# A change to a kernel

A Trainium2 kernel in Tile for eight cores. Each change is traced through the code before it is run; then its result is given, and at the end why.

## The inputs

From the reference program:

~~~python
D_MODEL = 2048
BATCH = 1
SEQ = 512
DEPTH = 1
PLE_DIM = 256
HEAD_DIM = 128
ATTN_HEADS = 8
RET_HEADS = 8
ATTN_WIDTH = ATTN_HEADS * HEAD_DIM
RET_WIDTH = RET_HEADS * HEAD_DIM
MIX_WIDTH = ATTN_WIDTH + RET_WIDTH
IN_COLS = 3 * ATTN_WIDTH + 4 * RET_WIDTH
D_FF = -(-(8 * D_MODEL) // (3 * 256)) * 256
MOBA_BLOCK = 256
MOBA_TOPK = 3
MOBA_Q_CHUNK = 32
RET_CHUNK = 128
ROPE_THETA = 10000.0
RMS_EPS = 1e-6
NEG_INF = -1e30
kernel_name = "hymba_moba_retnet_hybrid_layer"
_drawn_inputs = setup_float32
def setup_float32(seed: int = 0) -> dict:
    key = jax.random.key(0)
    ks = jax.random.split(key, 20)
    f32 = jnp.float32
    nrm = lambda k, shape, fan: jax.random.normal(k, shape, f32) * (fan ** -0.5)
    gain = lambda k, shape: 1.0 + 0.05 * jax.random.normal(k, shape, f32)
    return {
        "x": jax.random.normal(ks[0], (BATCH, SEQ, D_MODEL), f32),
        "p": jax.random.normal(ks[1], (DEPTH, BATCH, SEQ, PLE_DIM), f32),
        "g_mix": gain(ks[2], (DEPTH, D_MODEL)),
        "w_in": nrm(ks[3], (DEPTH, D_MODEL, IN_COLS), D_MODEL),
        "q_norm": gain(ks[4], (DEPTH, HEAD_DIM)),
        "k_norm": gain(ks[5], (DEPTH, HEAD_DIM)),
        "g_ret": gain(ks[6], (DEPTH, RET_WIDTH)),
        "w_o": nrm(ks[7], (DEPTH, MIX_WIDTH, D_MODEL), MIX_WIDTH),
        "g_ffn": gain(ks[8], (DEPTH, D_MODEL)),
        "w_gate": nrm(ks[9], (DEPTH, D_MODEL, D_FF), D_MODEL),
        "w_up": nrm(ks[10], (DEPTH, D_MODEL, D_FF), D_MODEL),
        "w_down": nrm(ks[11], (DEPTH, D_FF, D_MODEL), D_FF),
        "g_ple": gain(ks[12], (DEPTH, D_MODEL)),
        "w_ple_gate": nrm(ks[13], (DEPTH, D_MODEL, D_MODEL), D_MODEL),
        "b_ple_gate": 0.01 * jax.random.normal(ks[14], (DEPTH, D_MODEL), f32),
        "w_ple_proj": nrm(ks[15], (DEPTH, PLE_DIM, D_MODEL), PLE_DIM),
    }
def setup_float32(seed=0):
    import zlib
    import numpy as np
    out = dict(_drawn_inputs(seed))
    spreads = {}
    factors = {'q_norm': 8.0, 'k_norm': 8.0, 'g_ret': 2.746, 'g_ple': 23.881, 'b_ple_gate': 200.0}
    for name, (base, spread) in spreads.items():
        noise = np.random.default_rng([zlib.crc32(name.encode()), seed]).standard_normal(out[name].shape)
        drawn = base * np.exp(spread * noise) if base else spread * noise
        out[name] = __import__('jax').numpy.asarray(drawn.astype(out[name].dtype))
    for name, factor in factors.items():
        out[name] = (out[name] * factor).astype(out[name].dtype)
    return out
def setup_inputs():
    return {k: jnp.asarray(v).astype(jnp.bfloat16) for k, v in setup_float32(0).items()}
~~~

## The kernel

This version passes the check below.

~~~python
import numpy as np
from concourse import bass, mybir
GROUPS = [list(range(8))]
ALL = ("core_a", "core_b", "hbm")
BF = mybir.dt.bfloat16
F32 = mybir.dt.float32
ACT = mybir.ActivationFunctionType
ALU = mybir.AluOpType
AXX = mybir.AxisListType.X
P = 128
NT = 4
EPS = 1e-6
NEG = -1e30
def input_shard_spec():
    return {
        "x": (None, None, ALL),
        "g_mix": (None, ALL),
        "w_o": (None, None, ALL),
        "w_gate": (None, None, ALL),
        "w_up": (None, None, ALL),
        "w_down": (None, ALL, None),
        "w_ple_gate": (None, None, ALL),
        "w_ple_proj": (None, None, ALL),
        "g_ffn": (None, ALL),
        "g_ple": (None, ALL),
        "b_ple_gate": (None, ALL),
        "g_ret": (None, ALL),
    }
def _rope_tables():
    pos = np.arange(512, dtype=np.float32)
    fa = np.power(np.float32(10000.0), -np.arange(0, 128, 2, dtype=np.float32) / np.float32(128))
    fr = np.power(np.float32(10000.0), -np.linspace(0.0, 1.0, 64, dtype=np.float32))
    out = []
    for f in (fa, fr):
        ang = (pos[:, None] * f[None, :].astype(np.float32)).astype(np.float32)
        out += [np.cos(ang), np.sin(ang), -np.sin(ang)]
    tab = np.stack(out, axis=1).astype(np.float32)
    return np.ascontiguousarray(tab.reshape(NT, P, 6 * 64).transpose(1, 0, 2).reshape(P, -1))
def _decay_tables():
    h = np.arange(8, dtype=np.float32)
    lg = np.log(1.0 - np.power(2.0, -5.0 - h)).astype(np.float64)
    m = np.arange(P)[:, None]
    c = np.arange(P)[None, :]
    tab = np.zeros((8, P, NT, P), np.float64)
    for j in range(NT):
        rel = (c - m + P * (3 - j)).astype(np.float64)
        for i in range(8):
            tab[i, :, j, :] = np.where(rel >= 0, np.exp(lg[i] * np.maximum(rel, 0.0)), 0.0)
    return np.ascontiguousarray((tab * 128.0**-0.5).astype(np.float32).reshape(8 * P, NT * P))
def _consts():
    q = np.arange(P)
    mask = np.where(q[None, :] > q[:, None], np.float32(NEG), np.float32(0.0))
    return np.concatenate([np.eye(P, dtype=np.float32), mask], axis=1).astype(mybir.dt.np(BF))
def kernel(tc, ins, outs):
    nc = tc.nc
    v, s, pe, sp = nc.vector, nc.scalar, nc.tensor, nc.sync
    out = outs[0][0]
    x = ins["x"][0]
    rope_d = nc.inline_tensor(_rope_tables(), name="rope_tab")
    decay_d = nc.inline_tensor(_decay_tables(), name="decay_tab")
    const_d = nc.inline_tensor(_consts(), name="const_tab")
    from contextlib import ExitStack
    with ExitStack() as es:
        wp = es.enter_context(tc.sbuf_pool(name="weights", bufs=1))
        wsh = es.enter_context(tc.sbuf_pool(name="wshared", bufs=16))
        cp = es.enter_context(tc.sbuf_pool(name="consts", bufs=1))
        w1 = es.enter_context(tc.sbuf_pool(name="work1", bufs=1))
        wk = es.enter_context(tc.sbuf_pool(name="work", bufs=2))
        bg = es.enter_context(tc.sbuf_pool(name="big", bufs=10))
        ps = es.enter_context(tc.psum_pool(name="psum", bufs=8))
        def big(shape, dt=BF):
            return bg.tile(shape, dt, name="big", tag="big")
        def bank(dt=F32):
            return ps.tile([P, 512 if dt == F32 else 1024], dt, name="bank", tag="bank")
        order = [("x", 0), ("x", 2), ("mix", 0), ("x1", 0), ("mix", 1), ("x1", 1), ("rs", 0),
                 ("mix", 2), ("x2", 0), ("x1", 2), ("rs", 1), ("mix", 3), ("o", 0), ("x2", 1), ("x1", 3), ("rs", 2),
                 ("o", 1), ("x2", 2), ("aa", 0), ("aa", 1), ("x2", 3), ("o", 2), ("o", 3)]
        opened = []
        def open_next():
            kind, t = order[0]
            if kind == "rs":
                return
            dst = [big([P, 8, {"o": 256, "mix": 256, "aa": 128}.get(kind, 258)]) for _ in range(2 if kind == "x" else 1)]
            cm = tc.collective(replica_groups=GROUPS, shared_outs=[d_[:] for d_ in dst], sems=1)
            opened.append((cm, cm.__enter__(), dst))
        def gather(kind, t, *srcs):
            assert order.pop(0) == (kind, t)
            cm, cc, dst = opened.pop()
            (recv,) = cc.sems
            how = {"rearrange": "R p S f -> S p R f"} if kind == "aa" else {"repeat": "R p f -> S p R f"}
            inc = sum(cc.remote_dma_broadcast_einops(d_[:], src, remote_sem=recv, **how) for d_, src in zip(dst, srcs))
            cc.wait_inc(recv, inc, acquire=[d_[:] for d_ in dst])
            cm.__exit__(None, None, None)
            if order:
                open_next()
            return dst if len(dst) > 1 else dst[0]
        def reduce_scatter(t, dst, src):
            assert order.pop(0) == ("rs", t)
            with tc.collective(replica_groups=GROUPS, shared_outs=[dst], shared_ins=[src], sems=1) as cc:
                (recv,) = cc.sems
                inc = cc.remote_dma_broadcast_einops(dst, src, remote_sem=recv, reduce="R p S n -> S p n", op=ALU.add)
                cc.wait_inc(recv, inc, acquire=[dst], acquire_for_writing=[src])
            open_next()
        xown = cp.tile([P, NT, 256], BF, name="xown")
        sp.dma_start(out=xown[:], in_=x.rearrange("(t p) c -> p t c", p=P))
        cst = cp.tile([P, 2, P], BF, name="cst")
        s.dma_start(out=cst[:].rearrange("p a b -> p (a b)"), in_=const_d[:, :])
        gv = cp.tile([8, P], BF, name="gv")
        gvm = cp.tile([2, P], BF, name="gvm")
        s.dma_start(out=gvm[:], in_=ins["g_mix"][0].rearrange("(k p) -> k p", p=P))
        warm_in = cp.tile([P, 1], F32, name="warm_in")
        v.memset(warm_in[:], 0.0)
        s.activation(warm_in[:], warm_in[:], ACT.Square)
        qkg = cp.tile([P, 2, P], BF, name="qkg")
        bple = cp.tile([P, 256], BF, name="bple")
        win = [wsh.tile([P, 7, P], BF, name="wsh", tag="wsh") for k in range(16)]
        wv = ins["w_in"][0].rearrange("(k p) (s c) -> k p s c", p=P, s=7)
        pid = sp.partition_id()
        win_dma = []
        SYNC = mybir.DependencyInfo(mybir.DependencyClass.Sync, mybir.DependencyReason.DATA)
        for k in range(16):
            i = sp.dma_start(out=win[k][:], in_=wv[k, :, :, bass.ds(pid * P, P)])
            i = getattr(i, "ins", i)
            if k >= 3:
                tc.add_manual_dep(i, win_dma[k - 3].name, SYNC, reason="pace the bulk loads")
            win_dma.append(i)
            if k == 8:
                for r, n in enumerate(("g_ffn", "g_ple")):
                    sp.dma_start(out=gv[2 * r : 2 * r + 2, :], in_=ins[n][0].rearrange("(k p) -> k p", p=P))
                sp.dma_start(out=gv[4:5, :], in_=ins["g_ret"][:, :])
                sp.dma_start(out=qkg[:, 0, :], in_=ins["q_norm"][0].partition_broadcast(P))
                sp.dma_start(out=qkg[:, 1, :], in_=ins["k_norm"][0].partition_broadcast(P))
                sp.dma_start(out=bple[:], in_=ins["b_ple_gate"][0].partition_broadcast(P))
        rope = cp.tile([P, NT, 2, 3, 64], F32, name="rope")
        rope2 = rope[:].rearrange("p t a b f -> p (t a b f)")
        sp.dma_start(out=rope2[:, 0:384], in_=rope_d[:, 0:384])
        decay = cp.tile([P, NT, P], F32, name="decay")
        sp.dma_start(out=decay[:].rearrange("p a c -> p (a c)"), in_=decay_d[bass.ds(pid * P, P), :])
        sp.dma_start(out=rope2[:, 384:1536], in_=rope_d[:, 384:1536])
        paced = []
        def load(dst, src):
            i = sp.dma_start(out=dst, in_=src)
            i = getattr(i, "ins", i)
            if len(paced) >= 5:
                tc.add_manual_dep(i, paced[-5].name, SYNC,
                                  reason="pace the bulk loads")
            paced.append(i)
        wo = [wp.tile([P, 4, 256], BF, name=f"wo{i}") for i in range(4)]
        wov = ins["w_o"][0].rearrange("(k p) c -> p k c", p=P)
        for i in range(4):
            load(wo[i][:], wov[:, 4 * i : 4 * i + 4, :])
        wgu = [wp.tile([P, 2, 704], BF, name=f"wgu{k}") for k in range(16)]
        for a, n in enumerate(("w_gate", "w_up")):
            for k in range(16):
                load(wgu[k][:, a, :], ins[n][0][k * P : (k + 1) * P, :])
        wtl = [wp.tile([P, P], BF, name=f"wtl{k}") for k in range(16)]
        def build_tail():
            for k in range(16):
                nc.gpsimd.tensor_copy(wtl[k][:].rearrange("p (a b) -> p a b", a=2), wgu[k][:, :, 640:704])
        wd = {}
        wd5 = [wp.tile([P, 1024], BF, name=f"wd5_{g}") for g in range(2)]
        for g in range(2):
            nc.gpsimd.memset(wd5[g][64:128, :], 0.0)
        def load_late():
            for k in range(6):
                n = P if k < 5 else 64
                for g in range(2):
                    w = wd5[g] if k == 5 else wsh.tile([P, 1024], BF, name="wsh", tag="wsh")
                    wd[k, g] = w
                    load(w[0:n, :], ins["w_down"][0][k * P : k * P + n, g * 1024 : (g + 1) * 1024])
            for i in range(4):
                w = wsh.tile([P, 4, 256], BF, name="wsh", tag="wsh")
                wpg.append(w)
                load(w[:], wpv[:, 4 * i : 4 * i + 4, :])
            load(pin[:], ins["p"][0, 0].rearrange("(t p) c -> p t c", p=P))
            load(wpj[:], ins["w_ple_proj"][0].rearrange("(k p) c -> p k c", p=P))
        pin = cp.tile([P, NT, 256], BF, name="pin")
        wpj = wp.tile([P, 2, 256], BF, name="wpj")
        wpg = []
        wpv = ins["w_ple_gate"][0].rearrange("(k p) c -> p k c", p=P)
        idb = cst[:, 0, :]
        msk = cst[:, 1, :]
        mcol = cp.tile([P, 1], BF, name="mcol")
        v.memset(mcol[:], 1.0 / 2048.0)
        onb = cp.tile([P, P], BF, name="onb")
        v.memset(onb[:], 1.0)
        gT = cp.tile([P, 7], F32, name="gT")
        gmix, gffn, gple, gret = gT[:, 0:2], gT[:, 2:4], gT[:, 4:6], gT[:, 6:7]
        def gains(lo, n, src):
            gp = bank(BF)
            pe.transpose(gp[:, 0:n], src[0:n, :], idb[0:n, 0:n])
            v.tensor_copy(gT[:, lo : lo + n], gp[:, 0:n])
        gains(0, 2, gvm)
        idf = cp.tile([P, P], F32, name="idf")
        ms = cp.tile([P, NT], F32, name="ms")
        rx = cp.tile([P, NT], F32, name="rx")
        rxd = cp.tile([P, NT], F32, name="rxd")
        rxh = cp.tile([P, NT], F32, name="rxh")
        hT = {}
        I32 = mybir.dt.int32
        def rsqrt(o, i):
            n = i.shape[1]
            h = wk.tile([P, 4], F32, name="nwh")
            y = wk.tile([P, 4], F32, name="nwy")
            y2 = wk.tile([P, 4], F32, name="nwz")
            for c in range(n):
                cc = slice(c, c + 1)
                v.tensor_scalar(h[:, cc], i[:, cc], EPS, -0.5, ALU.add, ALU.mult)
            for c in range(n):
                cc = slice(c, c + 1)
                v.tensor_scalar(y[:, cc].bitcast(I32), h[:, cc].bitcast(I32), 1, -1, ALU.logical_shift_right, ALU.bitwise_xor)
            for c in range(n):
                cc = slice(c, c + 1)
                v.tensor_scalar(y[:, cc].bitcast(I32), y[:, cc].bitcast(I32), float(0x9EF759E0), None, ALU.add)
            for it in range(2):
                for c in range(n):
                    cc = slice(c, c + 1)
                    v.scalar_tensor_tensor(y2[:, cc], y[:, cc], h[:, cc], y[:, cc], ALU.mult, ALU.mult)
                for c in range(n):
                    cc = slice(c, c + 1)
                    v.scalar_tensor_tensor((o if it == 1 else y)[:, cc], y2[:, cc], 1.5, y[:, cc], ALU.add, ALU.mult)
        def stage_x(t0, after=None):
            pays = []
            for t in (t0, t0 + 1):
                pay = wk.tile([P, 258], BF, name="pay0")
                jk = wk.tile([P, 256], BF, name="jk0")
                tp = bank(BF)
                for b in range(2):
                    pe.transpose(tp[:, b * P : (b + 1) * P], xown[:, t, b * P : (b + 1) * P], idb)
                s.activation(jk[:], xown[:, t, :], ACT.Square, scale=2048.0**-0.5, accum_out=ms[:, t : t + 1])
                for b in range(2):
                    v.tensor_scalar(pay[:, b * P : (b + 1) * P], tp[:, b * P : (b + 1) * P], gmix[:, b : b + 1], None, ALU.mult)
                pays.append(pay)
            for t, pay in zip((t0, t0 + 1), pays):
                i = v.tensor_copy(pay[:, 256:257], ms[:, t : t + 1])
                if after is not None:
                    tc.add_manual_dep(getattr(i, "ins", i), after.name, SYNC, reason="this exchange behind the loads that come first")
                v.tensor_tensor(pay[:, 257:258], ms[:, t : t + 1], pay[:, 256:257], ALU.subtract)
            hT[t0], hT[t0 + 1] = gather("x", t0, *[pay[:] for pay in pays])
        def stat_x(t):
            m = wk.tile([P, 1], F32, name="mx")
            v.tensor_reduce(m[:], hT[t][:, :, 256:258], mybir.AxisListType.XY, ALU.add)
            rsqrt(rx[:, t : t + 1], m[:])
            v.tensor_scalar(rxd[:, t : t + 1], rx[:, t : t + 1], 128.0**-0.5, None, ALU.mult)
            v.tensor_scalar(rxh[:, t : t + 1], rx[:, t : t + 1], 0.5, None, ALU.mult)
        za, zb = {}, {}
        def stage_a(ts):
            for t in ts:
                za[t], zb[t] = bank(), bank()
            for k in range(16):
                st, sp_ = k == 0, k == 15
                for t in ts:
                    w = win[k]
                    hk = hT[t][:, k // 2, (k % 2) * P : (k % 2 + 1) * P]
                    pe.matmul(za[t][:, 0:512], hk, w[:, 0:4, :], start=st, stop=sp_)
                    pe.matmul(zb[t][:, 0:384], hk, w[:, 4:7, :], start=st, stop=sp_)
                yield
        qkT = [cp.tile([P, 4, P], BF, name=f"qkT{t}") for t in range(NT)]
        vv = [cp.tile([P, 2, P], BF, name=f"vv{t}") for t in range(NT)]
        mixall = {}
        def stage_b(t):
            A, B = za[t], zb[t]
            n = t + 1
            r1 = rx[:, t : t + 1]
            m2 = wk.tile([P, 2], F32, name="m2")
            jk = wk.tile([P, 2, P], BF, name="jk")
            for h in range(2):
                s.activation(jk[:, h, :], A[:, h * P : (h + 1) * P], ACT.Square,
                             scale=rxd[:, t : t + 1], accum_out=m2[:, h : h + 1])
            rs2 = wk.tile([P, 2], F32, name="rs2")
            zr_s = w1.tile([P, 2, P], F32, name="zr_s")
            s.activation(zr_s[:, 0, :], A[:, 384:512], ACT.Copy, scale=r1)
            s.activation(zr_s[:, 1, :], B[:, 0:128], ACT.Copy, scale=r1)
            s.activation(vv[t][:, 1, :], B[:, 128:256], ACT.Copy, scale=r1)
            zg = wk.tile([P, P], F32, name="zg")
            s.activation(zg[:], B[:, 256:384], ACT.Copy, scale=rxh[:, t : t + 1])
            sl = wk.tile([P, P], F32, name="sl")
            s.activation(sl[:], zg[:], ACT.Tanh)
            s.activation(vv[t][:, 0, :], A[:, 256:384], ACT.Copy, scale=r1)
            rsqrt(rs2[:], m2[:])
            sqk = wk.tile([P, 2], F32, name="sqk")
            v.tensor_scalar(sqk[:], rs2[:], r1, None, ALU.mult)
            qk = wk.tile([P, 4, P], BF, name="qk")
            def rope_mul(kind, z_, e):
                zz = z_[:].rearrange("p h (a f) -> p h a f", a=2)
                m_ = w1.tile([P, 2, 2, 64], F32, name=f"mb{kind}")
                e.tensor_tensor(m_[:, :, 0, :], zz[:, :, 1, :], rope[:, t, kind, 2, :].unsqueeze(1).to_broadcast([P, 2, 64]), ALU.mult)
                e.tensor_tensor(m_[:, :, 1, :], zz[:, :, 0, :], rope[:, t, kind, 1, :].unsqueeze(1).to_broadcast([P, 2, 64]), ALU.mult)
                cc = rope[:, t, kind, 0, :].unsqueeze(1).to_broadcast([P, 4, 64])
                z4 = z_[:].rearrange("p h (a f) -> p (h a) f", a=2)
                e.tensor_tensor(z4, z4, cc, ALU.mult)
                e.tensor_tensor(qk[:, 2 * kind : 2 * kind + 2, :].rearrange("p h f -> p (h f)"),
                                z_[:].rearrange("p h f -> p (h f)"), m_[:].rearrange("p h a f -> p (h a f)"), ALU.add)
            rope_mul(1, zr_s, nc.gpsimd)
            yield
            za_s = w1.tile([P, 2, P], F32, name="za_s")
            for h in range(2):
                v.scalar_tensor_tensor(za_s[:, h, :], A[:, h * P : (h + 1) * P], sqk[:, h : h + 1], qkg[:, h, :], ALU.mult, ALU.mult)
            rope_mul(0, za_s, v)
            yield
            tp = bank(BF)
            for h in range(4):
                pe.transpose(tp[:, h * P : (h + 1) * P], qk[:, h, :], idb)
            v.tensor_copy(qkT[t][:].rearrange("p a b -> p (a b)"), tp[:, 0:512])
            yield
            R = bank()
            for j in range(n):
                pe.matmul(R[:, j * P : (j + 1) * P], qkT[j][:, 3, :], qkT[t][:, 2, :], start=True, stop=True)
            S = bank()
            for j in range(n):
                pe.matmul(S[:, j * P : (j + 1) * P], qkT[t][:, 0, :], qkT[j][:, 1, :], start=True, stop=j < t)
            pe.matmul(S[:, t * P : n * P], idb, msk, start=False, stop=True)
            pr = wk.tile([P, 512], BF, name="pr")
            v.tensor_tensor(pr[:, 0 : n * P], R[:, 0 : n * P],
                            decay[:, NT - n :, :].rearrange("p a b -> p (a b)"), ALU.mult)
            nm = wk.tile([P, 2], F32, name="nm")
            v.tensor_reduce(nm[:, 0:1], S[:, 0 : n * P], AXX, ALU.max, negate=True)
            v.tensor_scalar(nm[:, 1:2], nm[:, 0:1], 128.0**-0.5, None, ALU.mult)
            pf = w1.tile([P, 512], F32, name="pf")
            l = wk.tile([P, 2], F32, name="l")
            s.activation(pf[:, 0 : n * P], S[:, 0 : n * P], ACT.Exp, bias=nm[:, 1:2],
                         scale=128.0**-0.5, accum_out=l[:, 0:1])
            yield
            rr = bank()
            for j in range(n):
                pe.matmul(rr[:, 0:P], pr[:, j * P : (j + 1) * P], vv[j][:, 1, :], start=j == 0, stop=j == t)
            mr = wk.tile([P, 2], F32, name="mr")
            s.activation(jk[:, 0, :], rr[:, 0:P], ACT.Square, scale=128.0**-0.5, accum_out=mr[:, 0:1])
            v.reciprocal(l[:, 1:2], l[:, 0:1])
            pb = wk.tile([P, 512], BF, name="pb")
            v.tensor_scalar(pb[:, 0 : n * P], pf[:, 0 : n * P], l[:, 1:2], None, ALU.mult)
            yield
            pt = bank(BF)
            for j in range(n):
                pe.transpose(pt[:, j * P : (j + 1) * P], pb[:, j * P : (j + 1) * P], idb)
            pts = wk.tile([P, 512], BF, name="pts")
            s.copy(pts[:, 0 : n * P], pt[:, 0 : n * P])
            v.scalar_tensor_tensor(sl[:], sl[:], 1.0, zg[:], ALU.add, ALU.mult)
            rsqrt(mr[:, 1:2], mr[:, 0:1])
            ro = wk.tile([P, P], BF, name="ro")
            v.scalar_tensor_tensor(ro[:], rr[:, 0:P], mr[:, 1:2], sl[:], ALU.mult, ALU.mult)
            yield
            aT = bank()
            for j in range(n):
                pe.matmul(aT[:, 0:P], vv[j][:, 0, :], pts[:, j * P : (j + 1) * P], start=j == 0, stop=j == t)
            rT = bank(BF)
            pe.transpose(rT[:, 0:P], ro[:], idb)
            mix = wk.tile([P, 2, P], BF, name="mix")
            v.tensor_copy(mix[:, 0, :], aT[:, 0:P])
            v.tensor_scalar(mix[:, 1, :], rT[:, 0:P], gret, None, ALU.mult)
            mixall[t] = gather("mix", t, mix[:].rearrange("p a b -> p (a b)"))
        def stat_rows(t, sq, pay):
            st = bank()
            for b in range(2):
                pe.matmul(st[:, 0:1], sq[:, b, :], mcol[:], start=b == 0, stop=b == 1)
            v.tensor_copy(pay[:, 256:257], st[:, 0:1])
            v.tensor_tensor(pay[:, 257:258], st[:, 0:1], pay[:, 256:257], ALU.subtract)
        def token_scale(recv, name):
            m = wk.tile([P, 2], F32, name=name + "m")
            mh = wk.tile([P, 1], F32, name=name + "h")
            ml = wk.tile([P, 1], F32, name=name + "l")
            mb16 = wk.tile([P, 1], BF, name=name + "b")
            v.tensor_reduce(m[:, 0:1], recv[:, :, 256:258], mybir.AxisListType.XY, ALU.add)
            rsqrt(m[:, 1:2], m[:, 0:1])
            v.tensor_copy(mb16[:], m[:, 1:2])
            v.tensor_copy(mh[:], mb16[:])
            v.tensor_tensor(ml[:], m[:, 1:2], mh[:], ALU.subtract)
            dg = wk.tile([P, 2, P], BF, name=name + "g")
            v.tensor_scalar(dg[:, 0, :], idb, mh[:], None, ALU.mult)
            v.tensor_scalar(dg[:, 1, :], idb, ml[:], None, ALU.mult)
            def spread():
                rb = bank()
                for i in range(2):
                    pe.matmul(rb[:, 0:P], onb[:], dg[:, i, :], start=i == 0, stop=i == 1)
                o = wk.tile([P, P], F32, name=name + "d")
                v.tensor_copy(o[:], rb[:, 0:P])
                return o
            return spread
        x1o, x1all, rb2s, x2o, x2all = {}, {}, {}, {}, {}
        def stage_c(t):
            pay = wk.tile([P, 258], BF, name="pay2")
            sq = wk.tile([P, 2, P], BF, name="sq")
            xo = cp.tile([P, 256], F32, name=f"x1o{t}")
            x1o[t] = xo
            xcs = []
            for b in range(2):
                xc = bank()
                xcs.append(xc)
                cs = slice(b * P, (b + 1) * P)
                pe.matmul(xc[:, 0:P], xown[:, t, cs], idb, start=True, stop=False)
                for h in range(2):
                    for R in range(8):
                        k = h * 8 + R
                        pe.matmul(xc[:, 0:P], wo[k // 4][:, k % 4, cs], mixall[t][:, R, h * P : (h + 1) * P],
                                  start=False, stop=k == 15)
                s.activation(sq[:, b, :], xc[:, 0:P], ACT.Square)
                v.tensor_scalar(pay[:, cs], xc[:, 0:P], gffn[:, b : b + 1], None, ALU.mult)
                yield
            for b in range(2):
                s.copy(xo[:, b * P : (b + 1) * P], xcs[b][:, 0:P])
            yield
            stat_rows(t, sq, pay)
            x1all[t] = gather("x1", t, pay[:])
        hTs = [cp.tile([P, 6, P], BF, name=f"ffh{i}") for i in range(2)]
        for i in range(2):
            nc.gpsimd.memset(hTs[i][64:128, 5, :], 0.0)
        def stage_f(t):
            xa = x1all[t]
            G, Z = bank(), bank()
            def blocks(dst, j, w):
                for k in range(16):
                    pe.matmul(dst[:, j * P : (j + 1) * P], w(k),
                              xa[:, k // 2, (k % 2) * P : (k % 2 + 1) * P], start=k == 0, stop=k == 15)
            for j in range(4):
                blocks(G, j, lambda k: wgu[k][:, 0, j * P : (j + 1) * P])
                if j == 1:
                    spread = token_scale(xa, "rs1")
                if j == 3:
                    rs = spread()
                yield
            blocks(Z, 0, lambda k: wgu[k][:, 0, 512:640])
            yield
            blocks(Z, 2, lambda k: wtl[k][:])
            rb2 = wk.tile([P, P], F32, name="rb2")
            v.scalar_tensor_tensor(rb2[:], rs[:], 0.5, rs[:], ALU.mult, ALU.mult)
            rb2s[t] = rb2
            h = hTs[t % 2]
            gs = w1.tile([P, 6, P], F32, name="gs")
            gf = gs[:].rearrange("p a b -> p (a b)")
            v.tensor_tensor(gs[:, 0:4, :], G[:].rearrange("p (a b) -> p a b", a=4), rs[:].unsqueeze(1).to_broadcast([P, 4, P]), ALU.mult)
            s.activation(gf[:, 0:512], gf[:, 0:512], ACT.Tanh, scale=0.5)
            v.scalar_tensor_tensor(gf[:, 0:512], gf[:, 0:512], 1.0, G[:], ALU.add, ALU.mult)
            if t == NT - 1:
                v.tensor_tensor(gs[:, 0:4, :], gs[:, 0:4, :], rb2[:].unsqueeze(1).to_broadcast([P, 4, P]), ALU.mult)
            yield
            blocks(Z, 1, lambda k: wgu[k][:, 1, 512:640])
            v.tensor_tensor(gs[:, 4, :], Z[:, 0:P], rs[:], ALU.mult)
            v.tensor_tensor(gs[0:64, 5, :], Z[0:64, 256:384], rs[0:64, :], ALU.mult)
            s.activation(gf[:, 512:640], gf[:, 512:640], ACT.Tanh, scale=0.5)
            s.activation(gf[0:64, 640:768], gf[0:64, 640:768], ACT.Tanh, scale=0.5)
            v.scalar_tensor_tensor(gf[:, 512:640], gf[:, 512:640], 1.0, Z[:, 0:P], ALU.add, ALU.mult)
            v.scalar_tensor_tensor(gf[0:64, 640:768], gf[0:64, 640:768], 1.0, Z[0:64, 256:384], ALU.add, ALU.mult)
            if t == NT - 1:
                v.tensor_tensor(gs[:, 4, :], gs[:, 4, :], rb2[:], ALU.mult)
                v.tensor_tensor(gs[0:64, 5, :], gs[0:64, 5, :], rb2[0:64, :], ALU.mult)
            v.tensor_tensor(h[:, 4, :], gf[:, 512:640], Z[:, P : 2 * P], ALU.mult)
            v.tensor_tensor(h[0:64, 5, :], gf[0:64, 640:768], Z[64:128, 256:384], ALU.mult)
            yield
            for j in range(4):
                U = bank()
                blocks(U, 0, lambda k: wgu[k][:, 1, j * P : (j + 1) * P])
                v.tensor_tensor(h[:, j, :], gf[:, j * P : (j + 1) * P], U[:, 0:P], ALU.mult)
                yield
            last = t == NT - 1
            pay = [big([P, 8, P]) for g in range(2)] if last else big([P, 2048])
            for g in range(4):
                dn = bank()
                for j in range(4):
                    c = 8 * (g % 2) + 2 * j + g // 2 if last else g * 4 + j
                    for i, k in enumerate((4, 5, 0, 1, 2, 3)):
                        pe.matmul(dn[:, j * P : (j + 1) * P], wd[k, c // 8][:, (c % 8) * P : (c % 8 + 1) * P], h[:, k, :],
                                  start=i == 0, stop=i == 5)
                if last:
                    dst = pay[g // 2][:, 4 * (g % 2) : 4 * (g % 2) + 4, :].rearrange("p a b -> p (a b)")
                    v.tensor_copy(dst[:, 0:256], dn[:, 0:256])
                    s.copy(dst[:, 256:512], dn[:, 256:512])
                    if g % 2:
                        rsd[t, g // 2] = gather("aa", g // 2, pay[g // 2][:])
                else:
                    if g % 2:
                        v.tensor_copy(pay[:, g * 512 : (g + 1) * 512], dn[:])
                    else:
                        s.copy(pay[:, g * 512 : (g + 1) * 512], dn[:])
                    if g == 3:
                        r = wk.tile([P, 256], BF, name="rsd")
                        reduce_scatter(t, r[:], pay[:].rearrange("p (s n) -> p s n", s=8))
                        rsd[t] = r
                yield
        rsd = {}
        def stage_d(t):
            x2 = x1o[t]
            tm = wk.tile([P, 256], F32, name="tm")
            v.tensor_tensor(tm[:].rearrange("p (a b) -> p a b", a=2), rsd[t][:].rearrange("p (a b) -> p a b", a=2),
                            rb2s[t][:].unsqueeze(1).to_broadcast([P, 2, P]), ALU.mult)
            v.tensor_tensor(x2[:], x2[:], tm[:], ALU.add)
            x2o[t] = x2
            pay = wk.tile([P, 258], BF, name="pay4")
            sq = wk.tile([P, 2, P], BF, name="sq4")
            s.activation(sq[:].rearrange("p a b -> p (a b)"), x2[:], ACT.Square)
            v.tensor_tensor(pay[:, 0:256].rearrange("p (a b) -> p a b", a=2), x2[:].rearrange("p (a b) -> p a b", a=2),
                            gple.unsqueeze(2).to_broadcast([P, 2, P]), ALU.mult)
            yield
            stat_rows(t, sq, pay)
            x2all[t] = gather("x2", t, pay[:])
        def stage_d_last():
            t = NT - 1
            x2 = x1o[t]
            x2o[t] = x2
            pay = wk.tile([P, 258], BF, name="pay4")
            sq = wk.tile([P, 2, P], BF, name="sq4")
            for b in range(2):
                cs = slice(b * P, (b + 1) * P)
                acc = bank()
                for R in range(8):
                    pe.matmul(acc[:, 0:P], idb, rsd[t, b][:, R, :], start=R == 0, stop=R == 7)
                v.tensor_tensor(x2[:, cs], x2[:, cs], acc[:, 0:P], ALU.add)
                s.activation(sq[:, b, :], x2[:, cs], ACT.Square)
                v.tensor_scalar(pay[:, cs], x2[:, cs], gple[:, b : b + 1], None, ALU.mult)
                if b == 0:
                    yield
            stat_rows(t, sq, pay)
            x2all[t] = gather("x2", t, pay[:])
        def warm(n):
            w = bank()
            for _ in range(n):
                pe.matmul(w[:], idb, wo[0][:, 0:2, :], start=True, stop=True)
        proj = cp.tile([P, NT, 256], F32, name="proj")
        def stage_p(t):
            tp = bank(BF)
            for b in range(2):
                pe.transpose(tp[:, b * P : (b + 1) * P], pin[:, t, b * P : (b + 1) * P], idb)
            pT = wk.tile([P, 2, P], BF, name="pT")
            v.tensor_copy(pT[:].rearrange("p a b -> p (a b)"), tp[:, 0:256])
            yield
            pj = bank()
            for k in range(2):
                pe.matmul(pj[:, 0:256], pT[:, k, :], wpj[:, k, :], start=k == 0, stop=k == 1)
            v.tensor_scalar(proj[:, t, :], pj[:, 0:256], 0.5, None, ALU.mult)
        def stage_e(t):
            xa = x2all[t]
            m = wk.tile([P, 2], F32, name="me")
            v.tensor_reduce(m[:, 0:1], xa[:, :, 256:258], mybir.AxisListType.XY, ALU.add)
            rsqrt(m[:, 1:2], m[:, 0:1])
            yield
            xt = bank()
            for b in range(2):
                pe.transpose(xt[:, b * P : (b + 1) * P], x2o[t][:, b * P : (b + 1) * P], idf[:])
            pg = bank()
            for k in range(16):
                pe.matmul(pg[:, 0:256], xa[:, k // 2, (k % 2) * P : (k % 2 + 1) * P], wpg[k // 4][:, k % 4, :],
                          start=k == 0, stop=k == 15)
            yield
            pre = wk.tile([P, 256], F32, name="pre")
            v.scalar_tensor_tensor(pre[:], pg[:, 0:256], m[:, 1:2], bple[:], ALU.mult, ALU.add)
            s.activation(pre[:], pre[:], ACT.Tanh, scale=0.5)
            v.scalar_tensor_tensor(pre[:], pre[:], 1.0, proj[:, t, :], ALU.add, ALU.mult)
            po = wk.tile([P, 256], BF, name="po")
            v.tensor_tensor(po[:], pre[:], xt[:, 0:256], ALU.add)
            oa = gather("o", t, po[:])
            sp.dma_start(out=out[t * P : (t + 1) * P, :], in_=oa[:].rearrange("p r f -> p (r f)"))
        def run(g, n=1):
            for _ in range(n):
                next(g, None)
        with tc.manual_schedule(engines={mybir.EngineType.PE, mybir.EngineType.DVE, mybir.EngineType.Activation, mybir.EngineType.Pool}):
            c = [stage_c(t) for t in range(NT)]
            d = [stage_d(t) for t in range(NT)]
            e = [stage_e(t) for t in range(NT)]
            f = [stage_f(t) for t in range(NT)]
            open_next()
            b = [stage_b(t) for t in range(NT)]
            d[NT - 1] = stage_d_last()
            stage_x(0)
            v.tensor_copy(idf[:], idb)
            stat_x(0)
            stat_x(1)
            a01 = stage_a((0, 1))
            run(a01, 17)
            stage_x(2, win_dma[13])
            gains(2, 5, gv)
            a2, a3 = stage_a((2,)), stage_a((3,))
            run(b[0], 2)
            run(a2, 8)
            run(b[0])
            run(a2, 1)
            run(b[0])
            run(a2, 2)
            run(b[0])
            run(a2, 3)
            run(b[0])
            run(a2, 3)
            run(b[0])
            stat_x(2)
            stat_x(3)
            run(b[1])
            run(a3, 6)
            run(c[0], 3)
            run(a3, 1)
            run(c[0])
            build_tail()
            run(b[1])
            run(a3, 10)
            load_late()
            p_ = [stage_p(t) for t in range(NT)]
            def weave(g, plan):
                for i in range(15):
                    run(g)
                    for x_ in plan.get(i, ()):
                        run(x_)
            B1, B2, B3 = b[1], b[2], b[3]
            C1, C2, C3 = c[1], c[2], c[3]
            D0, D1, D2, D3 = d
            E0, E1, E2, E3 = e
            weave(f[0], {0: [B1], 1: [B1], 2: [B1], 4: [B1], 6: [B1], 8: [B2], 10: [C1, C1, C1], 11: [C1, B2], 13: [B2]})
            weave(f[1], {0: [B2], 1: [B2], 3: [B2], 5: [B2], 6: [D0], 9: [D0, B3], 10: [C2, C2, C2], 11: [C2, B3], 13: [B3]})
            weave(f[2], {0: [B3], 1: [B3], 2: [p_[0]], 3: [B3], 4: [p_[0], E0], 5: [B3], 6: [E0, D1], 7: [E0], 9: [D1, p_[1]], 10: [C3, C3, C3],
                         11: [C3, p_[1], p_[2]], 12: [p_[2], p_[3]], 13: [E1, p_[3]]})
            weave(f[3], {0: [E1], 1: [E1], 6: [D2], 9: [D2], 12: [E2]})
            run(D3)
            run(E2)
            run(D3)
            run(E2)
            warm(8)
            run(E3, 3)
~~~

## The check

Each version is built for the chip and then run in the instruction-level simulator with its race detector on. The run must end, and the outputs must be finite and agree with the reference within bounds. A version can fail by a data race, a semaphore race, a deadlock, NaN or inf, wrong values, a read of memory that it has not written, or a refusal by the build. The simulator fills memory that was never written with NaN and refuses most reads of bytes that still belong to an earlier tile. Tile gives a tile its slot at its first write; tiles of one tag take their slots in the order in which the code first writes them, while other ready work may be reordered; a deadlock over slots is found when the kernel is built.

## Change 1, to the kernel above

~~~diff
--- before.py
+++ after.py
@@ -14,6 +14,7 @@
 def input_shard_spec():
     return {
         "x": (None, None, ALL),
+        "w_in": (None, None, ALL),
         "g_mix": (None, ALL),
         "w_o": (None, None, ALL),
         "w_gate": (None, None, ALL),
@@ -72,7 +73,7 @@
             return bg.tile(shape, dt, name="big", tag="big")
         def bank(dt=F32):
             return ps.tile([P, 512 if dt == F32 else 1024], dt, name="bank", tag="bank")
-        order = [("x", 0), ("x", 2), ("mix", 0), ("x1", 0), ("mix", 1), ("x1", 1), ("rs", 0),
+        order = [("x", 0), ("x", 2), ("z", 0), ("z", 1), ("mix", 0), ("z", 2), ("x1", 0), ("z", 3), ("mix", 1), ("x1", 1), ("rs", 0),
                  ("mix", 2), ("x2", 0), ("x1", 2), ("rs", 1), ("mix", 3), ("o", 0), ("x2", 1), ("x1", 3), ("rs", 2),
                  ("o", 1), ("x2", 2), ("aa", 0), ("aa", 1), ("x2", 3), ("o", 2), ("o", 3)]
         opened = []
@@ -80,14 +81,14 @@
             kind, t = order[0]
             if kind == "rs":
                 return
-            dst = [big([P, 8, {"o": 256, "mix": 256, "aa": 128}.get(kind, 258)]) for _ in range(2 if kind == "x" else 1)]
+            dst = [big([P, 8, {"o": 256, "mix": 256, "aa": 128, "z": 128}.get(kind, 258)], F32 if kind == "z" else BF) for _ in range(2 if kind == "x" else 1)]
             cm = tc.collective(replica_groups=GROUPS, shared_outs=[d_[:] for d_ in dst], sems=1)
             opened.append((cm, cm.__enter__(), dst))
         def gather(kind, t, *srcs):
             assert order.pop(0) == (kind, t)
             cm, cc, dst = opened.pop()
             (recv,) = cc.sems
-            how = {"rearrange": "R p S f -> S p R f"} if kind == "aa" else {"repeat": "R p f -> S p R f"}
+            how = {"rearrange": "R p S f -> S p R f"} if kind in ("aa", "z") else {"repeat": "R p f -> S p R f"}
             inc = sum(cc.remote_dma_broadcast_einops(d_[:], src, remote_sem=recv, **how) for d_, src in zip(dst, srcs))
             cc.wait_inc(recv, inc, acquire=[d_[:] for d_ in dst])
             cm.__exit__(None, None, None)
@@ -115,14 +116,13 @@
         bple = cp.tile([P, 256], BF, name="bple")
         win = [wsh.tile([P, 7, P], BF, name="wsh", tag="wsh") for k in range(16)]
         wv = ins["w_in"][0].rearrange("(k p) (s c) -> k p s c", p=P, s=7)
-        pid = sp.partition_id()
         win_dma = []
         SYNC = mybir.DependencyInfo(mybir.DependencyClass.Sync, mybir.DependencyReason.DATA)
         for k in range(16):
-            i = sp.dma_start(out=win[k][:], in_=wv[k, :, :, bass.ds(pid * P, P)])
+            i = sp.dma_start(out=win[k][:], in_=wv[k])
             i = getattr(i, "ins", i)
-            if k >= 3:
-                tc.add_manual_dep(i, win_dma[k - 3].name, SYNC, reason="pace the bulk loads")
+            if k >= 4:
+                tc.add_manual_dep(i, win_dma[k - 4].name, SYNC, reason="pace the bulk loads")
             win_dma.append(i)
             if k == 8:
                 for r, n in enumerate(("g_ffn", "g_ple")):
@@ -135,8 +135,14 @@
         rope2 = rope[:].rearrange("p t a b f -> p (t a b f)")
         sp.dma_start(out=rope2[:, 0:384], in_=rope_d[:, 0:384])
         decay = cp.tile([P, NT, P], F32, name="decay")
+        pid = sp.partition_id()
         sp.dma_start(out=decay[:].rearrange("p a c -> p (a c)"), in_=decay_d[bass.ds(pid * P, P), :])
         sp.dma_start(out=rope2[:, 384:1536], in_=rope_d[:, 384:1536])
+        apid, vpid = s.partition_id(), v.partition_id()
+        asend = {j: ((apid * 7 + j) & 7) * P for j in (0, 1, 2)}
+        vsend = {j: ((vpid * 7 + j) & 7) * P for j in (3, 4, 5, 6, 7)}
+        arecv = {i: ((((apid + (i + 1)) >> 3) + i) & 7) * P for i in range(7)}
+        vrecv = {i: ((((vpid + (i + 1)) >> 3) + i) & 7) * P for i in range(2)}
         paced = []
         def load(dst, src):
             i = sp.dma_start(out=dst, in_=src)
@@ -194,8 +200,6 @@
         idf = cp.tile([P, P], F32, name="idf")
         ms = cp.tile([P, NT], F32, name="ms")
         rx = cp.tile([P, NT], F32, name="rx")
-        rxd = cp.tile([P, NT], F32, name="rxd")
-        rxh = cp.tile([P, NT], F32, name="rxh")
         hT = {}
         I32 = mybir.dt.int32
         def rsqrt(o, i):
@@ -222,7 +226,7 @@
         def stage_x(t0, after=None):
             pays = []
             for t in (t0, t0 + 1):
-                pay = wk.tile([P, 258], BF, name="pay0")
+                pay = w1.tile([P, 258], BF, name=f"pay0_{t}")
                 jk = wk.tile([P, 256], BF, name="jk0")
                 tp = bank(BF)
                 for b in range(2):
@@ -231,55 +235,61 @@
                 for b in range(2):
                     v.tensor_scalar(pay[:, b * P : (b + 1) * P], tp[:, b * P : (b + 1) * P], gmix[:, b : b + 1], None, ALU.mult)
                 pays.append(pay)
+            yield
+            e = nc.gpsimd if after is not None else v
             for t, pay in zip((t0, t0 + 1), pays):
-                i = v.tensor_copy(pay[:, 256:257], ms[:, t : t + 1])
+                i = e.tensor_copy(pay[:, 256:257], ms[:, t : t + 1])
                 if after is not None:
                     tc.add_manual_dep(getattr(i, "ins", i), after.name, SYNC, reason="this exchange behind the loads that come first")
-                v.tensor_tensor(pay[:, 257:258], ms[:, t : t + 1], pay[:, 256:257], ALU.subtract)
+                e.tensor_tensor(pay[:, 257:258], ms[:, t : t + 1], pay[:, 256:257], ALU.subtract)
             hT[t0], hT[t0 + 1] = gather("x", t0, *[pay[:] for pay in pays])
         def stat_x(t):
             m = wk.tile([P, 1], F32, name="mx")
             v.tensor_reduce(m[:], hT[t][:, :, 256:258], mybir.AxisListType.XY, ALU.add)
             rsqrt(rx[:, t : t + 1], m[:])
-            v.tensor_scalar(rxd[:, t : t + 1], rx[:, t : t + 1], 128.0**-0.5, None, ALU.mult)
-            v.tensor_scalar(rxh[:, t : t + 1], rx[:, t : t + 1], 0.5, None, ALU.mult)
-        za, zb = {}, {}
-        def stage_a(ts):
-            for t in ts:
-                za[t], zb[t] = bank(), bank()
+        zall = {}
+        def stage_a(t):
+            za, zb = bank(), bank()
+            pay = big([P, 8, P], F32)
+            pf = pay[:].rearrange("p a b -> p (a b)")
+            v.memset(pf[:, bass.ds(vsend[7], P)], 0.0)
             for k in range(16):
                 st, sp_ = k == 0, k == 15
-                for t in ts:
-                    w = win[k]
-                    hk = hT[t][:, k // 2, (k % 2) * P : (k % 2 + 1) * P]
-                    pe.matmul(za[t][:, 0:512], hk, w[:, 0:4, :], start=st, stop=sp_)
-                    pe.matmul(zb[t][:, 0:384], hk, w[:, 4:7, :], start=st, stop=sp_)
-                yield
+                hk = hT[t][:, k // 2, (k % 2) * P : (k % 2 + 1) * P]
+                pe.matmul(za[:, 0:512], hk, win[k][:, 0:4, :], start=st, stop=sp_)
+                pe.matmul(zb[:, 0:384], hk, win[k][:, 4:7, :], start=st, stop=sp_)
+                if k < 15:
+                    yield
+            for j in (4, 5, 6, 3):
+                src = za[:, j * P : (j + 1) * P] if j < 4 else zb[:, (j - 4) * P : (j - 3) * P]
+                v.tensor_scalar(pf[:, bass.ds(vsend[j], P)], src, rx[:, t : t + 1], None, ALU.mult)
+            for j in (0, 1, 2):
+                s.activation(pf[:, bass.ds(asend[j], P)], za[:, j * P : (j + 1) * P], ACT.Copy, scale=rx[:, t : t + 1])
+            yield
+            zall[t] = gather("z", t, pay[:])
         qkT = [cp.tile([P, 4, P], BF, name=f"qkT{t}") for t in range(NT)]
         vv = [cp.tile([P, 2, P], BF, name=f"vv{t}") for t in range(NT)]
         mixall = {}
         def stage_b(t):
-            A, B = za[t], zb[t]
+            z = zall[t][:].rearrange("p a b -> p (a b)")
             n = t + 1
-            r1 = rx[:, t : t + 1]
+            def sec(i, where=arecv):
+                return z[:, bass.ds(where[i], P)]
             m2 = wk.tile([P, 2], F32, name="m2")
             jk = wk.tile([P, 2, P], BF, name="jk")
             for h in range(2):
-                s.activation(jk[:, h, :], A[:, h * P : (h + 1) * P], ACT.Square,
-                             scale=rxd[:, t : t + 1], accum_out=m2[:, h : h + 1])
-            rs2 = wk.tile([P, 2], F32, name="rs2")
+                s.activation(jk[:, h, :], sec(h), ACT.Square, scale=128.0**-0.5, accum_out=m2[:, h : h + 1])
+            sqk = wk.tile([P, 2], F32, name="sqk")
             zr_s = w1.tile([P, 2, P], F32, name="zr_s")
-            s.activation(zr_s[:, 0, :], A[:, 384:512], ACT.Copy, scale=r1)
-            s.activation(zr_s[:, 1, :], B[:, 0:128], ACT.Copy, scale=r1)
-            s.activation(vv[t][:, 1, :], B[:, 128:256], ACT.Copy, scale=r1)
+            s.copy(zr_s[:, 0, :], sec(3))
+            s.copy(zr_s[:, 1, :], sec(4))
+            s.copy(vv[t][:, 1, :], sec(5))
+            s.copy(vv[t][:, 0, :], sec(2))
             zg = wk.tile([P, P], F32, name="zg")
-            s.activation(zg[:], B[:, 256:384], ACT.Copy, scale=rxh[:, t : t + 1])
+            s.activation(zg[:], sec(6), ACT.Copy, scale=0.5)
             sl = wk.tile([P, P], F32, name="sl")
             s.activation(sl[:], zg[:], ACT.Tanh)
-            s.activation(vv[t][:, 0, :], A[:, 256:384], ACT.Copy, scale=r1)
-            rsqrt(rs2[:], m2[:])
-            sqk = wk.tile([P, 2], F32, name="sqk")
-            v.tensor_scalar(sqk[:], rs2[:], r1, None, ALU.mult)
+            rsqrt(sqk, m2[:])
             qk = wk.tile([P, 4, P], BF, name="qk")
             def rope_mul(kind, z_, e):
                 zz = z_[:].rearrange("p h (a f) -> p h a f", a=2)
@@ -295,7 +305,7 @@
             yield
             za_s = w1.tile([P, 2, P], F32, name="za_s")
             for h in range(2):
-                v.scalar_tensor_tensor(za_s[:, h, :], A[:, h * P : (h + 1) * P], sqk[:, h : h + 1], qkg[:, h, :], ALU.mult, ALU.mult)
+                v.scalar_tensor_tensor(za_s[:, h, :], sec(h, vrecv), sqk[:, h : h + 1], qkg[:, h, :], ALU.mult, ALU.mult)
             rope_mul(0, za_s, v)
             yield
             tp = bank(BF)
@@ -559,36 +569,51 @@
             open_next()
             b = [stage_b(t) for t in range(NT)]
             d[NT - 1] = stage_d_last()
-            stage_x(0)
+            x01, x23 = stage_x(0), stage_x(2, win_dma[11])
+            run(x01, 2)
+            run(x23)
             v.tensor_copy(idf[:], idb)
+            run(x23)
             stat_x(0)
+            a = [stage_a(t) for t in range(NT)]
+            run(a[0], 11)
             stat_x(1)
-            a01 = stage_a((0, 1))
-            run(a01, 17)
-            stage_x(2, win_dma[13])
+            for _ in range(5):
+                run(a[0])
+                run(a[1])
             gains(2, 5, gv)
-            a2, a3 = stage_a((2,)), stage_a((3,))
-            run(b[0], 2)
-            run(a2, 8)
+            run(a[0])
+            run(a[1], 6)
             run(b[0])
-            run(a2, 1)
+            run(a[1], 4)
+            stat_x(2)
+            run(a[1])
+            run(a[1])
+            run(a[2], 1)
             run(b[0])
-            run(a2, 2)
+            run(a[2], 4)
             run(b[0])
-            run(a2, 3)
+            run(a[2], 3)
             run(b[0])
-            run(a2, 3)
+            run(b[1])
+            run(a[2], 3)
             run(b[0])
-            stat_x(2)
             stat_x(3)
+            run(a[2], 3)
+            run(b[0])
+            run(a[2], 2)
+            run(b[0])
+            run(a[2], 2)
+            run(a[3], 4)
             run(b[1])
-            run(a3, 6)
             run(c[0], 3)
-            run(a3, 1)
+            run(a[3], 3)
             run(c[0])
+            run(b[1])
+            run(a[3], 9)
+            run(a[3], 2)
             build_tail()
             run(b[1])
-            run(a3, 10)
             load_late()
             p_ = [stage_p(t) for t in range(NT)]
             def weave(g, plan):
~~~

### Trace

1. The hunks in order.
- `input_shard_spec` shards `w_in` by columns, so each core holds 7168/8 = 896.
- `order` gains four `("z", t)` entries.
- `open_next` and `gather` learn kind "z": F32 `[P, 8, 128]`, tag "big", rearranging.
- The `win` load is `wv[k]`, paced by 4.
- `pid` moves down, and ACT and DVE get `apid`, `vpid` and offset tables.
- `rxd` and `rxh` go.
- `stage_x` becomes a generator with `w1` payloads and, for x2, Pool statistics.
- `stage_a` takes one `t`, scales into a big tile and gathers.
- `stage_b` reads `zall[t]` through register offsets.
- The driver is reordered.

2. Sharded weights. Is `win[k]` still complete? `"(k p) (s c) -> k p s c"` with s=7 over 896 columns gives c=128, so `wv[k]` is [128, 7, 128], exactly the tile. Local block j on core c is global block 7c+j. A section is 1024 columns, 8 blocks, so global block g is section g//8, head g%8. All 16 tiles are written whole before their matmuls.

3. Send slots. Does every payload slot get its bytes? Slot = `((pid * 7 + j) & 7)`, the head of block 7c+j.
- Core 0: j=0..6 go to slots 0..6, j=7 to slot 7.
- Core 3: 21+j gives 5,6,7,0,1,2,3, then j=7 gives 4.
- Core 7: 49+j gives 1..7, then 0.

Eight distinct slots each time. DVE writes j=3..6 and the zeros of j=7; ACT writes 0,1,2. The 1024 floats are all written, so no NaN is sent.

4. Receive slots. After `"R p S f -> S p R f"`, core h holds source R in slot R. Section i for head h is block 8i+h, from core (8i+h)//7 = i+(i+h)//7. The code computes `((pid+i+1)>>3)+i`.
- h=0, i=6: 7>>3=0, so 6; 48//7=6.
- h=4, i=3: 8>>3=1, so 4; 28//7=4.
- h=7, i=6: 14>>3=1, so 7; 55//7=7.

All agree, and the largest offset is 896, so the slice ends at 1024. The zero slot is never read as a section.

5. Engine registers. Does any engine use another's pid? `vsend` appears on `v.memset` and `v.tensor_scalar`, `asend` on `s.activation`. `sec` defaults to `arecv` and feeds only `s.*`; the DVE read says `sec(h, vrecv)`, with h 0 and 1 present in that table. The Pool rope work reads static `zr_s`. The `& 7` expressions are the new operand form; the passing lines show only `pid * P` in `bass.ds`. How the builder bounds `&` and `>>` is not printed, so it stays a small uncertainty.

6. Arithmetic. z is now scaled by rx before sending. Formerly the square used rx·128^-0.5 on raw data, and `sqk` = rs2·rx; now the square scales z by 128^-0.5, and `sqk` = rsqrt multiplies z. These are equal. The gate has `scale=0.5` on scaled z, formerly rxh. Sections 0,1,2,3,4,5,6 go to q, k, v, rq, rk, rv, gate as before. `rsqrt(sqk, m2[:])` passes a tile, which the body only indexes.

7. PSUM sharing. ACT reads `za` blocks 0–2 and DVE block 3: same bank, both engines. The Trainium skill's PSUM page says even two reads on one bank and quadrant collide. Both are accesses to one tile, and Tile serializes same-bank pairs of engines within a tensor. The dynamic writes to one `pay` are likewise tracked accesses of one tile. No unordered pair remains.

8. Collective order against the driver. `run(x01, 2)` gathers x0; the second `run(x23)` gathers x2 and opens z0. `a[0]`: 11 runs do k=0..10, four loop trips do 11..14, the fifth does k=15 and the scaling; the run after `gains` gathers z0. `a[1]`: 5+6+4 gives k=0..14, one run ends it, one gathers z1, opening mix0. `a[2]`: 1+4+3+3+3 = 14, then 2 reach k=15. `b[0]`'s seventh run then gathers mix0, and the next `run(a[2], 2)` gathers z2. `a[3]` runs 4, 3; `c[0]`'s fourth run gathers x1 0; 9 more reach k=15; `run(a[3], 2)` gathers z3. The popped order is x0, x2, z0, z1, mix0, z2, x1 0, z3, as listed. `b[1]` has four runs before weaving, and weave indexes 0,1,2 finish it with mix1; later calls are no-ops. x1 1 follows at `C1`. No assertion trips.

9. Producers before reads. `stat_x(0..3)` each precede the scaling of the same t: `stat_x(1)` before `a[1]`, `stat_x(2)` before k=15 of `a[1]`, `stat_x(3)` before the end of `a[2]`. Each `stage_b` body starts after its z gather; `b[1]` first runs after z1. `rxd` and `rxh` have no remaining user.

10. Big slots, 10 of 4128 bytes; a z tile is 8·128·4 = 4096 and fits. First writes: hT0–3, z0, pay0, pay1, z1, mix0, pay2 make ten. z2, the eleventh, comes after `a[0]` and `a[1]` finished with hT0, hT1 and their payloads, all earlier in engine order. At pay3 the live set is at most hT3, z1, mix0, pay2, z2, x1 0, pay3. In f[0], z2, z3, x1 0, mix1, x1 1 and the down payload remain below ten. No slot waits for later work.

11. Other pools. Is a bank cycle possible? `a[0]`+`a[1]` hold 4 banks and `gains` 1; `a[2]` with R and S holds 4; `a[3]` with two `xc` holds 4, plus one statistic bank. `b` no longer pins za and zb. Starting `b[1]` before `b[0]` ends shares `jk`, `zg`, `sl`, which have two slots; `zr_s` and `mb1` have one, and `b[0]`'s Pool use precedes. `pf` of `b[1]` follows `b[0]`. `wsh` reuse follows `a[3]`'s last matmul. Space growth is about 1 KiB of `pay0_t`, offset by removed tiles.

12. Pool statistics. `e.tensor_copy` and `e.tensor_tensor` use only SBUF (`ms`, `pay`), legal for Pool, and both work within the same partitions, so each Q7 core rereads its own bytes. Pool waits for `win_dma[11]`, which the SP queue issues without needing Pool. The local `e` hides the outer list `e` only inside `stage_x`, which does not use that list. `wd5` and `hTs` memsets only order around this.

13. Weighing. No certain fault was met. The riskiest new access is the register-offset read `z[:, bass.ds(where[i], P)]` of the exchanged tile; `arecv = ((((apid + (i + 1)) >> 3) + i) & 7) * P` closes it with the right source core at both ends. What remains is the builder's treatment of those expressions. The forecast is a pass.

Verdict before the run: it passes the check (chance of passing: 83 in 100).

### Result

The version passed the check.

## Why change 1 passed

A near version read memory that it had not written, or went out of bounds:

~~~text
concourse.bass_interp.WorkerFailure: Worker process crashed during simulation: 1 (exit code 1), 2 (exit code 1), 3 (exit code 1), 4 (exit code 1), 5 (exit code 1), 6 (exit code 1), 7 (exit code 1)
Worker 1 raised RuntimeError: Attempt to read data for sbuf tensor big_407 (id: 109) accessed memory that's uninitialized
(The other workers' errors are in this exception's `raised`, and on stderr.)
~~~

From that version to this one:

~~~diff
--- before.py
+++ after.py
@@ -141,5 +141,5 @@
         apid, vpid = s.partition_id(), v.partition_id()
         asend = {j: ((apid * 7 + j) & 7) * P for j in (0, 1, 2)}
-        vsend = {j: ((vpid * 7 + j) & 7) * P for j in (3, 4, 5, 6)}
+        vsend = {j: ((vpid * 7 + j) & 7) * P for j in (3, 4, 5, 6, 7)}
         arecv = {i: ((((apid + (i + 1)) >> 3) + i) & 7) * P for i in range(7)}
         vrecv = {i: ((((vpid + (i + 1)) >> 3) + i) & 7) * P for i in range(2)}
@@ -251,4 +251,7 @@
         def stage_a(t):
             za, zb = bank(), bank()
+            pay = big([P, 8, P], F32)
+            pf = pay[:].rearrange("p a b -> p (a b)")
+            v.memset(pf[:, bass.ds(vsend[7], P)], 0.0)
             for k in range(16):
                 st, sp_ = k == 0, k == 15
@@ -258,6 +261,4 @@
                 if k < 15:
                     yield
-            pay = big([P, 8, P], F32)
-            pf = pay[:].rearrange("p a b -> p (a b)")
             for j in (4, 5, 6, 3):
                 src = za[:, j * P : (j + 1) * P] if j < 4 else zb[:, (j - 4) * P : (j - 3) * P]
~~~

The layout could most easily have broken at the eighth slot of each z payload. `w_in` sharded over eight cores leaves 896 columns, seven blocks of 128. The payload `big([P, 8, P], F32)` has eight slots, and `"R p S f -> S p R f"` pushes one to every core. The seven scalings, on DVE and ACT, fill the slots of j = 0 to 6. Only `v.memset(pf[:, bass.ds(vsend[7], P)], 0.0)` fills the last. On core 1 that is slot 14 & 7 = 6.

In the near version `vsend` ended at 6 and there was no memset, so one slot of 128 floats per partition was never written. Its message names a read of uninitialized bytes in `big_407`. The message names no instruction, but the push is the only reader of `pay`, and no receiver reads the spare slot.

The deciding rule is the checker's: a push reads its whole source, and the simulator refuses bytes never written. The contents of the slot do not matter to the result. The sender's spare slot stands for block 7c+7. On cores 0 to 6 that is the next core's first block, and `arecv` makes the receiver take it from core c+1; on core 7 it would be block 56, which does not exist. Zeros there therefore change no value. What the near version would do on a chip is not run.

The trace in hindsight. The forecast was right. Step 3 decided it: eight distinct slots, with the zeros of j=7 completing the payload, "so no NaN is sent". Step 4 showed that the zero slot is never read as a section.

Step 11 is false in "offset by removed tiles". The growth is two more `pay0` tiles of 516 bytes, 1032 bytes, while the removed `rxd`, `rxh` and two `rs2` buffers hold 16 + 16 + 16 = 48 bytes before padding.

Step 5 left open how the builder treats `&` and `>>` in offsets; the pass settles that it accepts them here.

To carry over. When an exchange has more slots than a core has blocks to send, list every slot of the payload with its writer on a few cores. A slot that no receiver uses is still read by the push and must be written first.
